# A change to a kernel

A Trainium2 kernel in Tile. Each change is traced through the code before it is run; then its result is given, and at the end why.

## The inputs

From the reference program:

~~~python
D_MODEL = 2048
BATCH = 1
SEQ = 256
DEPTH = 2
RMS_EPS = 1e-5
HEAD_DIM = 64
SWA_Q_HEADS = (D_MODEL // 2) // HEAD_DIM
SWA_GQA_RATIO = 4
SWA_KV_HEADS = SWA_Q_HEADS // SWA_GQA_RATIO
SWA_GROUP = SWA_Q_HEADS // SWA_KV_HEADS
WINDOW = 128
BLOCK = 128
MLSTM_HEADS = 4
MLSTM_V_DIM = (D_MODEL // 2) // MLSTM_HEADS
MLSTM_QK_DIM = MLSTM_V_DIM // 2
MLSTM_CHUNK = 128
GATE_SOFTCAP = 15.0
FOX_HEAD_DIM = 128
FOX_HEADS = D_MODEL // FOX_HEAD_DIM
FOX_BLOCK = 128
FFN_HIDDEN = -(-(8 * D_MODEL) // (3 * 256)) * 256
EVEN_SIZES = (SWA_Q_HEADS * HEAD_DIM, SWA_KV_HEADS * HEAD_DIM, SWA_KV_HEADS * HEAD_DIM,
              MLSTM_HEADS * MLSTM_QK_DIM, MLSTM_HEADS * MLSTM_QK_DIM,
              MLSTM_HEADS * MLSTM_V_DIM, MLSTM_HEADS * MLSTM_V_DIM,
              MLSTM_HEADS, MLSTM_HEADS)
EVEN_IN = sum(EVEN_SIZES)
EVEN_MIX = SWA_Q_HEADS * HEAD_DIM + MLSTM_HEADS * MLSTM_V_DIM
FOX_IN = sum(FOX_SIZES)
FOX_MIX = FOX_HEADS * FOX_HEAD_DIM
def setup_inputs(seed: int = 0) -> dict:
    key = jax.random.key(seed)
    ks = jax.random.split(key, 18)
    f32 = jnp.float32
    n_even = (DEPTH + 1) // 2
    n_odd = DEPTH // 2
    nrm = lambda k, shape, s: s * jax.random.normal(k, shape, f32)
    return {
        'x': nrm(ks[0], (BATCH, SEQ, D_MODEL), 1.0),
        'norm_mix': 1.0 + nrm(ks[1], (DEPTH, D_MODEL), 0.02),
        'norm_ffn': 1.0 + nrm(ks[2], (DEPTH, D_MODEL), 0.02),
        'norm_final': 1.0 + nrm(ks[3], (D_MODEL,), 0.02),
        'w_in_even': nrm(ks[4], (n_even, D_MODEL, EVEN_IN), D_MODEL ** -0.5),
        'w_out_even': nrm(ks[5], (n_even, EVEN_MIX, D_MODEL), EVEN_MIX ** -0.5),
        'swa_sinks': nrm(ks[6], (n_even, SWA_Q_HEADS), 0.5),
        'mlstm_b_i': nrm(ks[7], (n_even, MLSTM_HEADS), 0.1),
        'mlstm_b_f': jax.random.uniform(ks[8], (n_even, MLSTM_HEADS), f32, 3.0, 6.0),
        'mlstm_head_gain': 1.0 + nrm(ks[9], (n_even, MLSTM_HEADS * MLSTM_V_DIM), 0.02),
        'w_in_odd': nrm(ks[10], (n_odd, D_MODEL, FOX_IN), D_MODEL ** -0.5),
        'fox_b_f': jax.random.uniform(ks[11], (n_odd, FOX_HEADS), f32, 1.0, 4.0),
        'w_out_odd': nrm(ks[12], (n_odd, FOX_MIX, D_MODEL), FOX_MIX ** -0.5),
        'w_gate': nrm(ks[13], (DEPTH, D_MODEL, FFN_HIDDEN), D_MODEL ** -0.5),
        'w_up': nrm(ks[14], (DEPTH, D_MODEL, FFN_HIDDEN), D_MODEL ** -0.5),
        'w_down': nrm(ks[15], (DEPTH, FFN_HIDDEN, D_MODEL), FFN_HIDDEN ** -0.5),
    }
def setup_inputs(seed=0):
    import zlib
    import numpy as np
    out = dict(_drawn_inputs(seed))
    spreads = {}
    factors = {'norm_ffn': 2.854,
     'norm_final': 8.649,
     'swa_sinks': 2.866,
     'mlstm_b_i': 64.0,
     'mlstm_head_gain': 6.388}
    for name, (base, spread) in spreads.items():
        noise = np.random.default_rng([zlib.crc32(name.encode()), seed]).standard_normal(out[name].shape)
        drawn = base * np.exp(spread * noise) if base else spread * noise
        out[name] = __import__('jax').numpy.asarray(drawn.astype(out[name].dtype))
    for name, factor in factors.items():
        out[name] = (out[name] * factor).astype(out[name].dtype)
    return out
~~~

## The kernel

This version passes the check below. Parts that the changes do not touch are left out, as marked.

~~~python
from contextlib import ExitStack
import concourse.bass as bass
import concourse.tile as tile
from concourse import mybir
from concourse._compat import with_exitstack
F32 = mybir.dt.float32
BF16 = mybir.dt.bfloat16
F32R = mybir.dt.float32r
U16 = mybir.dt.uint16
AF = mybir.ActivationFunctionType
ALU = mybir.AluOpType
AX = mybir.AxisListType.X
PSUM = bass.MemoryType.PSUM
DRAM = bass.MemoryType.DRAM
P = 128
D = 2048
S = 256
NT = S // P
KT = D // P
FF = 5632
NB = 512
CK = 2
EPS = 1e-5
NEG = -1.0e30
SWA_H, HD, KVH = 16, 64, 4
ML_H, QK, VD = 4, 128, 256
FOX_H, FD = 16, 128
OFF_QS, OFF_KS = 0, 1024
OFF_QM, OFF_KM, OFF_VM, OFF_OM = 1536, 2048, 2560, 3584
CAP = 15.0
FILL = 16
WARM = 12
ORDER = ((0, 0), (0, 1), (1, 2), (0, 3), (1, 4), (0, 5), (1, 6), (0, 7))
DOWN = {
# ... lines 35 to 37 left out
DOWN_END = ((0, 0), (0, 1), (1, 2), (0, 3), (0, 5), (1, 4), (0, 6), (0, 7))
QK_ORDER = ((0, 0), (0, 1), (1, 2), (0, 4), (1, 3), (0, 5), (1, 6), (0, 7))
V_AT = 8
TURN_QK = (0, 1, 2, 3)
SCORES_AT = -1
HEAD_STEPS = ((0, 1), (0, 2), (0, 1, 3), (2, 1), (0, 3), (1, 2), (2, 3))
TURN_AT = (1, 2, 3, 5)
TURN_DOWN = (2, 3, 4, 6)
MID = 6
MID_DOWN = (4, 5, 5)
RAWS = 4
PARTS = (0, 3, 7, 11)
PASS = ((0, 1, 2, 3), (4, 5, 6), (7, 8, 9, 10))
DOWN_TURNED = ((0, 0), (0, 1), (1, 2), (0, 3), (1, 6), (0, 7), (1, 4), (0, 5))
def mixed_of(order):
    return [p for w, p in order if w]
# ... lines 54 to 74 left out
):
    nc = tc.nc
    sp_ = ctx.enter_context(tc.tile_pool(name="split", bufs=1))
    xh = sp_.tile([P, KT, S], F32R, name="xh")
    xl = sp_.tile([P, KT, S], F32R, name="xl")
    mh = sp_.tile([P, KT, S], F32R, name="mh")
    ml = sp_.tile([P, KT, S], F32R, name="ml")
    wp = ctx.enter_context(tc.tile_pool(name="wp", bufs=6))
    wr = ctx.enter_context(tc.tile_pool(name="wr", bufs=4))
    cp = ctx.enter_context(tc.tile_pool(name="cp", bufs=1))
    sm = ctx.enter_context(tc.tile_pool(name="sm", bufs=2))
    fill = ctx.enter_context(tc.tile_pool(name="fill", bufs=1)).tile([P, FILL], F32, name="fill")
    nc.gpsimd.memset(fill[:, 0:8], 0.0)
    pa = ctx.enter_context(tc.tile_pool(name="pa", bufs=4, space=PSUM))
    pm = ctx.enter_context(tc.tile_pool(name="pm", bufs=4, space=PSUM))
    dp = ctx.enter_context(tc.tile_pool(name="dp", bufs=1, space=DRAM))
    warm = cp.tile([P, 1], F32, name="warm")
# ... lines 92 to 94 left out
    gp = early.enter_context(tc.tile_pool(name="gp", bufs=1))
    xc = gp.tile([P, KT, S], F32, name="xc")
    gT = cp.tile([P, 4 * KT], F32, name="gT")
# ... lines 98 to 101 left out
    def load_raw(w, k0, c0, n, pool=wr, bufs=4):
        raw = pool.tile([P, CK, NB], F32, tag="raw", name="raw", bufs=bufs)
        load[0] = nc.sync.dma_start(
            raw[:, :, 0:n], w[k0 * P : (k0 + CK) * P, c0 : c0 + n].rearrange("(k p) n -> p k n", p=P)
        )
        return raw
    wi = w_in_even[0]
    h = cp.tile([P, NT, D], F32, name="h")
# ... lines 110 to 112 left out
    def load_first(k0):
        raw = wr.tile([P, CK, NB], F32, tag="raw", name="raw", bufs=4)
        for a in range(CK):
            k = k0 + a
            load[0] = nc.sync.dma_start(raw[:, a, :], wi[k * P : (k + 1) * P, OFF_KS : OFF_KS + NB])
        firsts.append(raw)
        ahead.append(raw)
# ... lines 120 to 125 left out
    ones = cp.tile([P, P], F32, name="ones")
    nc.gpsimd.memset(ones, 1.0)
    pw = pm.tile([P, 4, P], F32, tag="pm", name="pw")
    for i in range(WARM):
        nc.tensor.matmul(pw[:, i % 4, :], ones, ones, start=True, stop=True)
    ident = cp.tile([P, P], F32, name="ident")
# ... lines 132 to 135 left out
    upper = cp.tile([P, P], F32, name="upper")
# ... lines 137 to 139 left out
    mhalf = cp.tile([P, 8], F32, name="mhalf")
    nc.gpsimd.memset(mhalf, -0.5)
    bias_g = cp.tile([P, 8], F32, name="bias_g")
    sink = cp.tile([P, SWA_H], F32, name="sink")
    bias_f = cp.tile([P, FOX_H], F32, name="bias_f")
    def small_loads():
        nc.sync.dma_start(bias_g[:, 0:4], mlstm_b_i[0].partition_broadcast(P))
        nc.sync.dma_start(bias_g[:, 4:8], mlstm_b_f[0].partition_broadcast(P))
        nc.sync.dma_start(sink, swa_sinks[0].partition_broadcast(P))
        nc.sync.dma_start(bias_f, fox_b_f[0].partition_broadcast(P))
# ... lines 150 to 157 left out
    def load_chunk(w, k0, c0, n):
        raw = ahead.pop(0) if ahead else load_raw(w, k0, c0, n)
        return split_chunk(raw, n, CK if any(raw is f for f in firsts) else 1)
    def split_chunk(raw, n, parts=1):
        hi = wp.tile([P, CK, NB], F32R, tag="hi", name="hi")
        lo = wp.tile([P, CK, NB], F32R, tag="lo", name="lo")
# ... lines 164 to 176 left out
    def new_acc():
        return [pa.tile([P, NB], F32, tag="acc", name="acc") for _ in range(NT)]
    def run_due(todo, step):
        while todo and todo[0][0] <= step:
            with tc.issue_after(latest[0].ins):
                todo.pop(0)[1]()
    def gemm(acc, lhs, w, c0, n, k_from, k_to, k_all, skew=1, halves=None):
        k0 = k_from
        while k0 < k_to:
            last = k_to == k_all and k0 + skew * CK >= k_all
            chunks = [load_chunk(w, kc, c0, n) for kc in range(k0, k_all if last else k0 + CK, CK)]
            order = [(i, t) for i in range(len(chunks) * CK) for t in range(NT)]
            if last:
                order.sort(key=lambda it: it[1])
            order = [(i, t, acc[t], 0, n, 0) for i, t in order]
            if last and halves:
                head = [it for it in order if it[1] < NT - 1]
                end = [it[0] for it in order if it[1] == NT - 1]
                order = head + [
                    (i, NT - 1, half, a * n // 2, (a + 1) * n // 2, k0) for a, half in enumerate(halves) for i in end
                ]
            for i, t, bank_, c0_, c1_, begins in order:
                k = k0 + i
                hi, lo = (c[:, i % CK, c0_:c1_] for c in chunks[i // CK])
                ah, al = lhs(k)
                ts = slice(t * P, (t + 1) * P)
                o = bank_[:, 0 : c1_ - c0_]
                ends = k == k_all - 1 or bool(halves and t == NT - 1 and not last and k == k_all - skew * CK - 1)
                nc.tensor.matmul(o, ah[:, ts], hi, start=(k == begins), stop=False)
                nc.tensor.matmul(o, ah[:, ts], lo, start=False, stop=False)
                last_mm[0] = nc.tensor.matmul(o, al[:, ts], hi, start=False, stop=ends)
            k0 += len(chunks) * CK
    def x_of(k):
        return xh[:, k, :], xl[:, k, :]
    def m_of(k):
        return mh[:, k, :], ml[:, k, :]
    def project(w, c0, n):
        acc = new_acc()
        gemm(acc, x_of, w, c0, n, 0, KT, KT)
        return acc
    sums = {}
    def square_sum(key, n):
        if n == 0:
            sums[key] = sm.tile([P, NT, 4], F32, tag="ss", name="ss")
        for t in range(NT):
            junk = sm.tile([P, NB], BF16, tag="junk", name="junk", bufs=1)
            nc.scalar.activation(
                junk, h[:, t, n * NB : (n + 1) * NB], AF.Square, accum_out=sums[key][:, t, n : n + 1]
            )
    def rstd(key):
        tot = sm.tile([P, NT], F32, tag="tot", name="tot")
        nc.vector.reduce_sum(tot, sums[key], axis=AX)
        nc.vector.tensor_scalar(tot, tot, 1.0 / D, EPS, op0=ALU.mult, op1=ALU.add)
        r = sm.tile([P, NT], F32, tag="r", name="r")
        last_pow[0] = nc.gpsimd.tensor_tensor(out=r, in0=tot, in1=mhalf[:, 0:NT], op=ALU.pow)
        return r
    def sums_of(room, sh, sl, copies, full=None):
        if full is None:
            full = room.tmp([P, 2, NT, P], "full")
            copies(full.rearrange("p i t q -> p i (t q)"))
        s = room.tmp([P, 4, P], "s4")
        nc.vector.tensor_tensor(out=s[:, 0, :], in0=full[:, 0, 1, :], in1=full[:, 1, 1, :], op=ALU.add)
        nc.vector.tensor_tensor(out=s[:, 1, :], in0=s[:, 0, :], in1=full[:, 0, 0, :], op=ALU.subtract)
        nc.vector.tensor_tensor(out=s[:, 2, :], in0=full[:, 0, 0, :], in1=full[:, 0, 1, :], op=ALU.subtract)
        nc.vector.tensor_tensor(out=s[:, 3, :], in0=full[:, 1, 0, :], in1=s[:, 1, :], op=ALU.subtract)
        split_plain(sh, sl, s)
    def turn_planes(turned, flat):
        if len(turned) == 1:
            nc.sync.dma_start_transpose(turned[0], flat.rearrange("p b n -> p (b n)"))
            return
        for b in range(2):
            nc.sync.dma_start_transpose(turned[b], flat[:, b, :])
    def join_planes(cb, turned):
        for b in range(2):
            one = turned[b] if len(turned) == 2 else turned[0][:, 8 * b : 8 * b + 8, :]
            nc.scalar.copy(
                cb[:, :, b].rearrange("p (k t q) -> p k t q", k=4, t=NT), one.rearrange("p (t k) q -> p k t q", t=NT)
            )
    def turn_scaled(room, idx, n, extra=None):
        hu = h[:, :, n * NB : (n + 1) * NB].bitcast(U16).rearrange("p t (n b) -> p t n b", b=2)
        flat, turned, ct = room.turn_tiles(n % 2)
        for b in range(2):
            nc.scalar.copy(flat[:, b, :].rearrange("p (t n) -> p t n", t=NT), hu[:, :, :, b])
        def start():
            with tc.issue_after(load[0].ins):
                turn_planes(turned, flat)
        def join():
# ... lines 264 to 273 left out
            for half in range(2):
                pair = 2 * n + half
                if extra is None or pair not in mixed_of(ORDER):
                    continue
                m = mixed_of(ORDER).index(pair)
                def copies(full, half=half, pair=pair):
                    for i in range(2):
                        g = gT[:, idx * KT + 2 * pair + i : idx * KT + 2 * pair + i + 1]
                        nc.scalar.mul(full[:, i, :], cols[:, 2 * half + i, :], g)
                sums_of(room, extra[0][:, m, :, :], extra[1][:, m, :, :], copies)
        return start, join
    def split_plain(dst_h, dst_l, src):
        last_split[0] = nc.scalar.copy(dst_h, src)
        nc.vector.tensor_tensor(out=dst_l, in0=src, in1=dst_h.bitcast(F32), op=ALU.subtract)
    def add_out(acc, n):
        for t in range(NT):
            o = h[:, t, n * NB : (n + 1) * NB]
            nc.vector.tensor_tensor(out=o, in0=acc[t], in1=o, op=ALU.add)
    def transpose_many(dst, srcs, ps=(pm, "pm")):
        m = len(srcs)
        pt = ps[0].tile([P, 4, P], F32, tag=ps[1], name="ptm")
        for i, s_ in enumerate(srcs):
            nc.tensor.transpose(pt[:, i, :], s_, ident)
        nc.vector.tensor_copy(dst, pt[:, 0:m, :])
    def attention(sp, q_of, k_of, v_of, dv, scale, bias0, bias1, k_tile, sinks=None, negc=None, s=None, ps=((pm, "pm"), (pm, "pm")), flats=None):
        if s is None:
            whole = sp.tile([P, 4, 3 * P], F32, tag="s", name="s", bufs=2)
            s = [whole[:, a:4:2, :] for a in range(2)]
        for half in range(2):
            hs = slice(half, 4, 2)
            p0 = ps[half][0].tile([P, 2, P], F32, tag=ps[half][1], name="p0")
# ... lines 305 to 310 left out
            p1 = ps[half][0].tile([P, 2, S], F32, tag=ps[half][1], name="p1")
# ... lines 312 to 318 left out
        mx = sm.tile([P, NT, 4], F32, tag="mx", name="mx")
# ... lines 320 to 322 left out
        neg = sm.tile([P, NT, 4], F32, tag="neg", name="neg")
        den = sm.tile([P, NT, 4], F32, tag="den", name="den")
        if sinks is not None:
            sk = sinks[:, None, :].broadcast_to([P, NT, 4])
            nc.vector.tensor_tensor(out=mx, in0=mx, in1=sk, op=ALU.max)
            nc.vector.tensor_scalar(neg, mx, -1.0, None, op0=ALU.mult)
# ... lines 329 to 339 left out
        if sinks is not None:
            es = sm.tile([P, NT, 4], F32, tag="es", name="es")
# ... lines 342 to 344 left out
        rec = sm.tile([P, NT, 4], F32, tag="rec", name="rec")
        nc.vector.reciprocal(rec, den)
        for b in range(NT):
            for j in range(4):
                e = s[j % 2][:, j // 2, parts[b]]
                last_mul[0] = nc.vector.tensor_scalar(e, e, rec[:, b, j : j + 1], None, op0=ALU.mult)
        if sinks is None:
            t01 = sp.tile([P, 6, S], F32, tag="t01", name="t01", bufs=1)
        if flats:
            n = 6 * P
            fu = [f[:, 0:n].bitcast(U16) for f in flats]
            at = t01.rearrange("p g s -> p (g s)") if sinks is None else whole.rearrange("p j n -> p (j n)")
            tu = at.bitcast(U16).rearrange("p (h i q) -> p h i q", h=2, q=P)
            for half in range(2):
                su = s[half].bitcast(U16).rearrange("p j (n b) -> p j n b", b=2)
                for b in range(2):
                    to = fu[half][:, b * n : (b + 1) * n].rearrange("p (j n) -> p j n", j=2)
                    if sinks is None:
                        nc.scalar.copy(to, su[:, :, :, b])
                    else:
                        nc.scalar.copy(to, su[:, :, :, b])
            yield
            with tc.issue_after(load[0].ins):
                for half in range(2):
                    nc.sync.dma_start_transpose(tu[:, half, :, :], fu[half])
            yield
            for half in range(2):
                cb = fu[half].rearrange("p (n b) -> p n b", b=2)
                for b in range(2):
                    nc.scalar.copy(cb[:, :, b].rearrange("p (i q) -> p i q", q=P), tu[:, half, 6 * b : 6 * b + 6, :])
            joined = [f[:, 0:n].rearrange("p (j n) -> p j n", j=2) for f in flats]
            yield
            per = P // dv
            pool, tag = (pa, "acc") if sinks is None else (pm, "pm")
            for q in range(0, 4 // per, 2):
                po = pool.tile([P, 2, S], F32, tag=tag, name="po")
                for i in range(2):
                    for u in range(per):
# ... lines 383 to 385 left out
                        nc.tensor.matmul(o[:, P:S], v_of(j, 1), e[:, S : 3 * P], start=False, stop=True)
                ks = slice(k_tile + q, k_tile + q + 2)
                split_plain(mh[:, ks, :], ml[:, ks, :], po)
            return
        yield
        if sinks is None:
            t0, t1 = t01[:, 0:4, :], t01[:, 4:6, :].rearrange("p a (j q) -> p (a j) q", q=P)
        else:
            t0 = sp.tile([P, 4, S], F32, tag="t0", name="t0", bufs=1)
            t1 = sp.tile([P, 4, P], F32, tag="t1", name="t1", bufs=1)
        for half in range(2):
            pt = pm.tile([P, 2, S], F32, tag="pm", name="pp")
            for jj in range(2):
                j = 2 * half + jj
                for b in range(NT):
                    nc.tensor.transpose(pt[:, jj, b * P : (b + 1) * P], s[j % 2][:, j // 2, b * P : (b + 1) * P], ident)
            nc.scalar.copy(t0[:, 2 * half : 2 * half + 2, :], pt)
        pt = pm.tile([P, 4, P], F32, tag="pm", name="pp1")
        for j in range(4):
            nc.tensor.transpose(pt[:, j, :], s[j % 2][:, j // 2, 2 * P : 3 * P], ident)
        nc.vector.tensor_copy(t1, pt)
        def pv(po, j):
            nc.tensor.matmul(po, v_of(j, 0), t0[:, j, :], start=True, stop=False)
            nc.tensor.matmul(po[:, P : 2 * P], v_of(j, 1), t1[:, j, :], start=False, stop=True)
        yield
        per = P // dv
        for q in range(0, 4 // per, 2):
            po = pm.tile([P, 2, S], F32, tag="pm", name="po")
            for i in range(2):
                for u in range(per):
                    pv(po[u * dv : (u + 1) * dv, i, :], (q + i) * per + u)
            ks = slice(k_tile + q, k_tile + q + 2)
            split_plain(mh[:, ks, :], ml[:, ks, :], po)
    def run_next(pending):
        if pending:
            with tc.issue_after(latest[0].ins):
                pending.pop(0)()
    def out_proj(w, idx, key, extra, room, begun=None, lead=0):
        last = KT - 4
        pending = []
        if lead:
            second = [new_acc() for _ in range(2)]
            gemm(second[0], m_of, w, 2 * NB, NB, 0, lead, KT)
        for n0 in (0, 2):
            if n0 == 0 and begun:
                accs = begun
            else:
                accs = second if lead else [new_acc() for _ in range(2)]
            for i in range(2):
                if n0:
                    for k0 in range(0, last, 4):
                        if i or k0 >= lead:
                            gemm(accs[i], m_of, w, (n0 + i) * NB, NB, k0, k0 + 4, KT)
                        if (k0 or lead) if i else k0 >= lead:
                            run_next(pending)
                gemm(accs[i], m_of, w, (n0 + i) * NB, NB, last, KT, KT)
                add_out(accs[i], n0 + i)
                pending += turn_scaled(room, idx, n0 + i, extra)
# ... lines 444 to 447 left out
    def three(o, ah, al, hi, lo, start, stop):
        nc.tensor.matmul(o, ah, hi, start=start, stop=False)
        nc.tensor.matmul(o, ah, lo, start=False, stop=False)
        nc.tensor.matmul(o, al, hi, start=False, stop=stop)
    def bank(par, name):
        return pm.tile([P, NB], F32, tag="pm", name=name) if par else pa.tile([P, NB], F32, tag="acc", name=name)
    class Room:
        def __init__(self, pool, raws=RAWS, two=None):
            self.pool, self.raws, self.two_ = pool, raws, two
        def raw(self, m, w, k0, c0):
            if self.two_ and m == 0:
                return load_raw(w, k0, c0, NB)
            return load_raw(w, k0, c0, NB, self.pool, self.raws)
        def t4(self):
            return self.pool.tile([P, 2, NB], F32, tag="t4", name="t4", bufs=1)
        def two(self):
            if self.two_:
                self.two_.append(self.two_.pop(0))
                if self.two_[-1] is None:
                    return [wp.tile([P, CK, NB], F32R, tag=tag, name=tag) for tag in ("hi", "lo")]
                return self.two_[-1]
            return [self.pool.tile([P, 2, NB], F32R, tag=tag, name=tag, bufs=2) for tag in ("ht", "lt")]
        def c(self):
            return self.pool.tile([P, 4, NB], F32, tag="c", name="c", bufs=1)
        def tmp(self, shape, name):
            return self.pool.tile(shape, F32, tag="tmp", name=name, bufs=2)
        def turn_tiles(self, odd):
            if odd:
                a, b, ct = (self.pool.tile([P, 2 * NB], F32, tag="raw", name="turn", bufs=self.raws) for _ in range(3))
                flat = a.bitcast(U16).rearrange("p (b n) -> p b n", b=2)
                turned = [b.bitcast(U16).rearrange("p (i q) -> p i q", q=P)]
                return flat, turned, ct
            c = self.c()
            flat = c[:, 2:4, :].bitcast(U16).rearrange("p a n -> p (a n)").rearrange("p (b n) -> p b n", b=2)
            turned = [self.pool.tile([P, 8, P], U16, tag="tmp", name="turned", bufs=2) for _ in range(2)]
            return flat, turned, c[:, 0:2, :].rearrange("p a n -> p (a n)")
    class Inside(Room):
        def __init__(self, pool, raws, two, at):
            super().__init__(pool, raws, two)
            self.at, self.turn = at, 0
        def t4(self):
            return self.at[:, 1, 0 : 2 * NB].rearrange("p (a n) -> p a n", a=2)
        def c(self):
            return self.at[:, 0, :].rearrange("p (a n) -> p a n", a=4)
        def tmp(self, shape, name):
            self.turn = 1 - self.turn
            v = self.at[:, 1, (2 + self.turn) * NB : (3 + self.turn) * NB]
            if len(shape) == 2:
                return v
            if len(shape) == 3:
                return v.rearrange("p (a q) -> p a q", a=shape[1])
            return v.rearrange("p (i t q) -> p i t q", i=shape[1], t=shape[2])
    def sums_from(room, sh, sl, lhs, pair):
        full = room.tmp([P, 2, NT, P], "full")
        for i in range(2):
            a, b = lhs(2 * pair + i)
            nc.vector.tensor_tensor(
                out=full[:, i, :, :].rearrange("p t q -> p (t q)"), in0=a.bitcast(F32), in1=b.bitcast(F32), op=ALU.add
            )
        sums_of(room, sh, sl, None, full)
    def pair_group(room, par, lhs, sums, mats, order, todo=(), row=lambda k: k, late=None):
# ... lines 509 to 512 left out
        t0, t1 = slice(0, P), slice(P, 2 * P)
        for pos, (kind, pair) in enumerate(order):
# ... lines 515 to 535 left out
            with ExitStack() as held:
# ... lines 537 to 543 left out
                hu = wp.tile([P, CK, NB], F32R, tag="hi", name="hi")
                lu = wp.tile([P, CK, NB], F32R, tag="lo", name="lo")
# ... lines 546 to 572 left out
    def ffn(layer, fp, room, pending, sx, sd, key, idx_next=None, key_next=None, finish=None, then=None):
        r = rstd(key)
        def sums_x(pair):
            j = mixed_of(ORDER).index(pair)
            return sx[0][:, j, :, :], sx[1][:, j, :, :]
        par, todo = 0, list(zip(TURN_AT, pending))
        pending = []
        for part, (g0, g1) in enumerate(zip(PARTS, PARTS[1:])):
# ... lines 581 to 583 left out
            for g in PASS[part]:
# ... lines 585 to 600 left out
                turned = [fp.tile([P, 8, P], U16, tag="tmp", name="turned") for _ in range(2)]
# ... lines 602 to 623 left out
            def sums_d(pair):
                j = pair // 2 - 1
                return sd[0][:, j, :, :], sd[1][:, j, :, :]
            def close(acc, n):
                if not end:
                    add_out(acc, n)
                elif idx_next is None:
                    finish(acc, n, gf)
                else:
                    add_out(acc, n)
                    pending.extend(turn_scaled(room, idx_next, n))
                    if n < 2:
                        square_sum(key_next, n)
            gf = None
            wd = w_down[layer][4 * g0 * P : 4 * g1 * P, :]
            for n0 in (0, 2):
                if end and idx_next is None and n0 == 2:
                    for n in (2, 3):
                        acc = new_acc()
                        halves = [pm.tile([P, NB // 2], F32, tag="pm", name="half") for _ in range(2)] if n == 3 else None
# ... lines 644 to 662 left out
                if end and idx_next is None:
                    gf = [fp.tile([P, CK, NB], F32, tag="raw", name="gf", bufs=RAWS) for _ in range(2)]
# ... lines 665 to 677 left out
    def close_layer(layer, w_out, idx, key, begun=None, **rest):
        with tc.tile_pool(name=f"fp{layer}", bufs=2) as fp:
            nd = max(len(mixed_of(o)) for o in DOWN.values())
            sd = [fp.tile([P, nd, 4, P], F32R, name=f"sd{i}", bufs=1) for i in range(2)]
            room = Room(fp)
            pending = out_proj(w_out, idx, key, sx, room, begun, 0 if layer else 4)
            ffn(layer, fp, room, pending, sx, sd, key, **rest)
    def free_halves():
        return [[m[:, k : k + 4, :].rearrange("p (a b) s -> p a (b s)", a=2) for m in (mh, ml)] for k in (8, 12)]
    def fold(plain, c, scales):
        for m in range(2):
            for t in range(NT):
                o, f = c[:, 2 * m + t, :], scales[m][:, t : t + 1]
                nc.scalar.mul(o, o, f)
                nc.vector.scalar_tensor_tensor(out=o, in0=plain[m][t], scalar=f, in1=o, op0=ALU.mult, op1=ALU.add)
    acc0 = new_acc()
    for k0, k1 in ((0, 2), (2, 4), (4, 6), (6, 8), (8, 12), (12, 16)):
        with ExitStack() as order:
# ... lines 696 to 699 left out
        for k in range(k0, k1):
# ... lines 701 to 703 left out
            )
        gemm(acc0, x_of, wi, OFF_KS, NB, k0, k1, KT)
        if k0 == 8:
            with tc.issue_after(load[0].ins):
                nc.sync.dma_start(xc[:, 12:16, :], xt[:, 12:16, :])
    early.close()
    acc1 = new_acc()
    for n in range(4):
        gemm(acc1, x_of, wi, OFF_QS, NB, 4 * n, 4 * n + 4, KT)
        if n == 3:
            with tc.issue_after(load[0].ins):
# ... lines 715 to 719 left out
    with tc.tile_pool(name="ev", bufs=1) as ev:
        dist = ev.tile([P, S], F32, name="dist")
# ... lines 722 to 728 left out
        gain = ev.tile([P, ML_H * VD], F32, name="gain")
        with tc.issue_after(last_pow[0].ins):
            nc.gpsimd.dma_start(gain, mlstm_head_gain[0].partition_broadcast(P))
        def natural(sp, acc, n, name, scale=r):
            t_ = sp.tile([P, NT, n], F32, tag=name, name=name)
            for t in range(NT):
                nc.scalar.mul(t_[:, t, :], acc[t][:, 0:n], scale[:, t : t + 1])
            return t_
        og = ev.tile([P, NT, ML_H * VD], F32, name="og")
        def gate_out(acc, c0, n):
            for t in range(NT):
                o = og[:, t, c0 : c0 + n]
                nc.scalar.activation(o, acc[t][:, 0:n], AF.Sigmoid, scale=r[:, t : t + 1])
                nc.gpsimd.tensor_tensor(out=o, in0=o, in1=gain[:, c0 : c0 + n], op=ALU.mult)
        with tc.tile_pool(name="sw", bufs=1) as sw:
            nk = KVH * HD
            kd = sw.tile([P, NT, KVH, 2, HD], F32, name="kd")
            vs = sw.tile([P, NT, nk], F32, name="vs")
# ... lines 747 to 753 left out
            ks = sw.tile([P, KVH, S], F32, name="ks")
            def turned(dst, src):
                whole = dst.rearrange("p g s -> p (g s)").bitcast(U16)
                flat = whole.rearrange("p (b n) -> p b n", b=2)
                su = src.bitcast(U16)
                for b in range(2):
                    nc.scalar.copy(flat[:, b, :], su.rearrange("p (n b) -> p n b", b=2)[:, :, b])
                room_ = su.rearrange("p (b i q) -> p b i q", b=2, q=P)
                with tc.issue_after(load[0].ins):
                    turn_planes([room_[:, b, :, :] for b in range(2)], flat)
                cb = whole.rearrange("p (n b) -> p n b", b=2)
                for b in range(2):
                    nc.scalar.copy(
                        cb[:, :, b].rearrange("p (g t q) -> p g t q", g=4, t=NT),
                        room_[:, b, :, :].rearrange("p (t g) q -> p g t q", t=NT),
                    )
                return dst
            turned(ks, kd.rearrange("p t g a d -> p (t g a d)"))
            def queries(qn):
                return turned(sw.tile([P, 4, S], F32, tag="qt", name="qt", bufs=1), qn.rearrange("p t n -> p (t n)"))
            def flats_of(g):
                if g not in (1,):
                    return None
                at = (h[:, 0, 0 : 2 * NB], h[:, 0, 2 * NB : 4 * NB]) if g % 2 else (h[:, 1, 0 : 2 * NB], h[:, 1, 2 * NB : 4 * NB])
                return at
            def swa(g, qall):
                qt = qall[:, (g % 2) * 2 : (g % 2) * 2 + 2, :]
                bias = sw.tile([P, 4, S], F32, tag="alibi", name="bias", bufs=2)
                for j in range(4):
                    slope = 2.0 ** (-8.0 * (4 * g + j + 1) / SWA_H)
                    nc.gpsimd.tensor_scalar(bias[:, j, :], dist, -slope, 1.0, op0=ALU.mult, op1=ALU.mult)
                def half_of(j):
                    return slice((j % 2) * HD, (j % 2 + 1) * HD)
                yield from attention(
                    sw,
                    lambda j, b: qt[half_of(j), j // 2, b * P : (b + 1) * P],
                    lambda j: ks[half_of(j), g, :],
                    lambda j, b: vs[:, b, g * HD : (g + 1) * HD],
                    HD,
                    HD**-0.5,
                    bias[:, :, P : 2 * P],
                    bias,
                    2 * g,
                    sinks=sink[:, 4 * g : 4 * g + 4],
                    flats=flats_of(g),
                )
            qn = natural(sw, acc1, NB, "qn")
            qall = queries(qn)
            zero, one = swa(0, qall), swa(1, qall)
            next(zero)
            next(one)
            qacc = new_acc()
            gemm(qacc, x_of, wi, OFF_QS + NB, NB, 0, 8, KT)
            gemm(qacc, x_of, wi, OFF_QS + NB, NB, 8, 12, KT)
            next(one)
            gemm(qacc, x_of, wi, OFF_QS + NB, NB, 12, KT, KT)
            next(zero)
            next(zero, None)
            qn = natural(sw, qacc, NB, "qn")
            qall = queries(qn)
            tacc, oacc = new_acc(), new_acc()
            c_t, c_o = OFF_OM + 768, OFF_OM + NB
            gemm(tacc, x_of, wi, c_t, 264, 0, 4, KT)
            next(one)
            next(one, None)
            two, three_ = swa(2, qall), swa(3, qall)
            next(two)
            next(three_)
            gemm(tacc, x_of, wi, c_t, 264, 4, KT, KT)
            gemm(oacc, x_of, wi, c_o, 256, 0, 4, KT)
            next(two)
            gemm(oacc, x_of, wi, c_o, 256, 4, 8, KT)
            next(two, None)
            gemm(oacc, x_of, wi, c_o, 256, 8, KT, KT)
            acc = tacc
            gates = ev.tile([P, NT, 8], F32, name="gates")
            for t in range(NT):
# ... lines 831 to 837 left out
            nlf = ev.tile([P, NT, 4], F32, name="nlf")
# ... lines 839 to 841 left out
            with tc.issue_after(ln_.ins):
                gate_out(oacc, NB, 256)
            oacc = new_acc()
            gemm(oacc, x_of, wi, OFF_OM, NB, 0, 4, KT)
            next(three_)
            gemm(oacc, x_of, wi, OFF_OM, NB, 4, 6, KT)
            next(three_, None)
            pu = pm.tile([P, NB], F32, tag="pm", name="pu")
            for c in range(NT):
# ... lines 851 to 854 left out
            ut = ev.tile([4, 2 * P + 1], F32, name="ut")
            nc.vector.tensor_copy(ut, pu[0:4, 0 : 2 * P + 1])
            mt = ev.tile([4, S], F32, name="mt")
            edge = ev.tile([4, 42], F32, name="edge")[:, 0:2]
# ... lines 859 to 865 left out
            )
            gemm(oacc, x_of, wi, OFF_OM, NB, 6, 10, KT)
        pn = pm.tile([P, NB], F32, tag="pm", name="pn")
        for c in range(NT):
# ... lines 870 to 874 left out
        nat = ev.tile([P, 3, NT, 4], F32, name="nat")
        nc.vector.tensor_copy(nat.rearrange("p a c h -> p (a c h)"), pn[:, 0:24])
        un = ev.tile([P, NT, 4], F32, name="un")
        nc.vector.tensor_tensor(out=un, in0=ig, in1=nat[:, 0, :, :], op=ALU.add)
        ex = ev.tile([P, 4, 4], F32, name="ex")
# ... lines 880 to 882 left out
        nc.scalar.activation(ex, ex, AF.Exp)
        gemm(oacc, x_of, wi, OFF_OM, NB, 10, 14, KT)
        scratch_m = dp.tile([ML_H, S], F32, name="scratch_m")
        nc.gpsimd.dma_start(scratch_m, mt)
        with tc.tile_pool(name="mp", bufs=1) as mp:
            s0 = [mp.tile([P, len(mixed_of(QK_ORDER)), 4, P], F32R, name=f"s0{i}") for i in range(2)]
            dt_ = mp.tile([P, ML_H, NT, P], F32, name="dt_")
            qmt, kmt = (mp.tile([P, ML_H, S], F32, name=nm) for nm in ("qmt", "kmt"))
            ce = mp.tile([P, ML_H, VD + 1], F32, name="ce")
            ve = mp.tile([P, NT, ML_H, VD + 1], F32, name="ve")
# ... lines 893 to 904 left out
            for j, pair in enumerate(mixed_of(QK_ORDER)):
                sums_from(room, s0[0][:, j, :, :], s0[1][:, j, :, :], x_of, pair)
            def sums_m(pair):
                j = mixed_of(QK_ORDER).index(pair)
                return s0[0][:, j, :, :], s0[1][:, j, :, :]
            gemm(oacc, x_of, wi, OFF_OM, NB, 14, KT, KT)
            gate_out(oacc, 0, NB)
            rq = sm.tile([P, NT], F32, tag="rq", name="rq")
            nc.vector.tensor_scalar(rq, r, QK**-0.5, None, op0=ALU.mult)
            plain, c = pair_group(room, 1, x_of, sums_m, [(wi, OFF_QM), (wi, OFF_KM)], QK_ORDER)
            fold(plain, c, (rq, r))
            qm, km = c[:, 0:2, :], c[:, 2:4, :]
# ... lines 917 to 920 left out
            ):
                whole = dst.rearrange("p g s -> p (g s)").bitcast(U16)
                flat = whole.rearrange("p (b n) -> p b n", b=2)
                turned = room_[:, 0 : 2 * NB].bitcast(U16).rearrange("p (b i q) -> p b i q", b=2, q=P)
                for b in range(2):
                    nc.scalar.copy(flat[:, b, :].rearrange("p (t n) -> p t n", t=NT), cu[:, 2 * m : 2 * m + 2, :, b])
                def start(flat=flat, turned=turned):
                    with tc.issue_after(load[0].ins):
                        turn_planes([turned[:, b, :, :] for b in range(2)], flat)
                def join(whole=whole, turned=turned):
                    cb = whole.rearrange("p (n b) -> p n b", b=2)
                    for b in range(2):
                        nc.scalar.copy(
                            cb[:, :, b].rearrange("p (g t q) -> p g t q", g=4, t=NT),
                            turned[:, b, :, :].rearrange("p (t g) q -> p g t q", t=NT),
                        )
                starts.append(start)
                joins.append(join)
            qsc = mp.tile([P, ML_H, QK], F32, name="qsc")
            kw = mp.tile([P, ML_H, QK], F32, name="kw")
# ... lines 941 to 944 left out
            qst = mp.tile([P, ML_H, P], F32, name="qst")
            def mlstm(hh):
                pc = bank(0, "pc")
                nc.tensor.matmul(pc[:, 0 : VD + 1], kw[:, hh, :], ve[:, 0, hh, :], start=True, stop=True)
                nc.vector.tensor_copy(ce[:, hh, :], pc[:, 0 : VD + 1])
                yield
                hv = mp.tile([P, NT, VD], F32, tag="hv", name="hv", bufs=2)
                st = sm.tile([P, 4, NT], F32, tag="st", name="st")
                for c in range(NT):
# ... lines 954 to 964 left out
                    junk = sm.tile([P, NB], BF16, tag="junk", name="junk", bufs=1)
# ... lines 966 to 1021 left out
            def fill_in(count):
                for _ in range(count):
                    if fillers:
                        m, k = fillers.pop(0)
                        gemm(begun0[m], m_of, w_out_even[0], m * NB, NB, k, k + 2, KT)
            fill_in(1)
            for c in range(NT):
                pq = pa.tile([P, ML_H, P], F32, tag="acc", name="pq")
# ... lines 1030 to 1041 left out
    late = ctx.enter_context(tc.tile_pool(name="late", bufs=1))
    sx = [late.tile([P, len(mixed_of(ORDER)), 4, P], F32R, name=f"sx{i}") for i in range(2)]
    wi1 = w_in_odd[0]
    VT = 2 * FD
# ... lines 1046 to 1048 left out
    FIRST_ODD = [(0, 0, NB, k) for k in range(0, 8, 2)] + [(1, 14 * FD, VT + FOX_H, k) for k in range(0, 8, 2)]
    FIRST_ODD += [(0, 0, NB, k) for k in (8, 10)]
    def first_values(pending):
        for acc, c0, n, k0 in FIRST_ODD:
            gemm((vacc0, tacc1)[acc], x_of, wi1, c_v + c0, n, k0, k0 + 2, KT)
            if (acc, k0) == (0, 10):
                with tc.issue_after(latest[0].ins):
                    square_sum("m1", 2)
                    square_sum("m1", 3)
            if (acc, k0) in ((0, 4), (0, 6), (1, 4), (0, 10)):
                run_next(pending)
    close_layer(0, w_out_even[0], 2, "f0", begun=begun0, idx_next=1, key_next="m1", then=first_values)
    r1 = rstd("m1")
    with tc.tile_pool(name="od", bufs=1) as od:
        def nat1(acc, n, name, bufs=1):
            t_ = od.tile([P, NT, n], F32, tag=name, name=name, bufs=bufs)
            for t in range(NT):
                nc.scalar.mul(t_[:, t, :], acc[t][:, 0:n], r1[:, t : t + 1])
            return t_
# ... lines 1068 to 1071 left out
        fg = od.tile([P, NT, FOX_H], F32, name="fg")
# ... lines 1073 to 1082 left out
        nl = od.tile([P, NT, FOX_H], F32, name="nl")
# ... lines 1084 to 1093 left out
        def sums_q(pair):
            j = mixed.index(pair)
            return sx[0][:, j, :, :], sx[1][:, j, :, :]
        pc = pm.tile([P, NB], F32, tag="pm", name="pcf")
# ... lines 1098 to 1100 left out
        negc = od.tile([P, NT, FOX_H], F32, name="negc")
        nc.vector.tensor_copy(negc.rearrange("p t h -> p (t h)"), pc[:, 0 : 2 * FOX_H])
        pr = pm.tile([P, NB], F32, tag="pm", name="prf")
# ... lines 1104 to 1106 left out
        negct = od.tile([FOX_H, S], F32, name="negct")
        nc.vector.tensor_copy(negct, pr[0:FOX_H, 0:S])
        scratch = dp.tile([FOX_H, S], F32, name="scratch")
        nc.gpsimd.dma_start(scratch, negct)
        last_join = [None]
        def turn_heads(c, places):
            cu = c.bitcast(U16).rearrange("p a (n b) -> p a n b", b=2)
            heads, starts, joins = [], [], []
            for m, turned in enumerate(places):
                a = od.tile([P, 4, S], F32, tag=("qt", "kt")[m], name="heads", bufs=2)
# ... lines 1117 to 1120 left out
                def start(flat=flat, turned=turned):
                    with tc.issue_after(load[0].ins):
                        turn_planes(turned, flat)
                def join(au=au, turned=turned):
                    cb = au.rearrange("p (n b) -> p n b", b=2)
                    for b in range(2):
                        last_join[0] = nc.scalar.copy(
                            cb[:, :, b].rearrange("p (g t q) -> p g t q", g=4, t=NT),
                            turned[b].rearrange("p (t g) q -> p g t q", t=NT),
                        )
# ... lines 1131 to 1134 left out
        def place(tile_):
            v = tile_.bitcast(U16)
            return [v[:, b * 2 * NB : (b + 1) * 2 * NB].rearrange("p (i q) -> p i q", q=P) for b in range(2)]
        def small_places():
            return [od.tile([P, 8, P], U16, tag="tmp", name="turned", bufs=2) for _ in range(2)]
        def attend(i, heads, s, ps, flats=None):
            qt, kt = heads
            cb1 = od.tile([P, 4, S], F32, tag="cb1", name="cb1", bufs=1)
            nc.gpsimd.dma_start(cb1, scratch[4 * i : 4 * i + 4, :].partition_broadcast(P))
            cb0 = od.tile([P, 4, P], F32, tag="cb0", name="cb0", bufs=1)
# ... lines 1145 to 1149 left out
            def v_of(j, b):
                if i == 3 and j >= 2:
                    return vtail[:, b, (j - 2) * FD : (j - 1) * FD]
                return vn[:, b, j * FD : (j + 1) * FD]
# ... lines 1154 to 1168 left out
        def begin(m, k0, k1):
            gemm(begun[m], m_of, w_out_odd[0], m * NB, NB, k0, k1, KT)
        begun = {}
        todo, heads = [], None
        for i in range(4):
# ... lines 1174 to 1178 left out
            if i == 0:
                t0 = od.tile([P, 6, S], F32, tag="t01", name="turn0", bufs=1)[:, 0:4, :]
# ... lines 1181 to 1185 left out
            spare = [
                od.tile([P, CK, NB], F32, tag="raw", name="s", bufs=2)
# ... lines 1188 to 1195 left out
            def values(k0, k1):
                gemm(vacc, x_of, wi1, c_v + i * NB, w, k0, k1, KT)
# ... lines 1198 to 1220 left out
            def values_of(i=i, gen=gen, vacc=vacc):
                next(gen, None)
                vns[i] = nat1(vacc, NB, "vn")
# ... lines 1224 to 1238 left out
    fs = cp.tile([P, NT, 5], F32, name="fs")
    ft = cp.tile([P, 3, NT], F32, name="ft")
    def finish(acc, n, gf, halves=None):
        gn_ = gf[n // CK][:, n % CK, :]
        for t in range(NT):
# ... lines 1244 to 1248 left out
            for a in range(pieces):
# ... lines 1250 to 1252 left out
                junk = sm.tile([P, NB], BF16, tag="junk", name="junk", bufs=1)
# ... lines 1254 to 1276 left out
_INS = [
# ... lines 1278 to 1294 left out
_OUTS = [((1, S, D), "float32")]
def kernel(**inputs):
# ... lines 1297 to 1307 left out
    for name in _INS:
        a = _np.ascontiguousarray(inputs[name])
        arrays[f"in_{name}_dram"] = a
        args.append(
            nc.dram_tensor(f"in_{name}_dram", a.shape, _mybir.dt.from_np(a.dtype), kind="ExternalInput").ap()
        )
    for i, (shape, dtype) in enumerate(_OUTS):
        dt = _mybir.dt.from_np(_np.dtype(dtype))
        args.append(nc.dram_tensor(f"out_{i}_dram", shape, dt, kind="ExternalOutput").ap())
# ... lines 1317 to 1321 left out
~~~

## The check

Each version is built for the chip and then run in the instruction-level simulator with its race detector on. The run must end, and the outputs must be finite and agree with the reference within bounds. A version can fail by a data race, a semaphore race, a deadlock, NaN or inf, wrong values, a read of memory that it has not written, or a refusal by the build. The simulator fills memory that was never written with NaN and refuses most reads of bytes that still belong to an earlier tile. Tile gives a tile its slot at its first write; tiles of one tag take their slots in the order in which the code first writes them, while other ready work may be reordered; a deadlock over slots is found when the kernel is built.

## Change 1, to the kernel above

~~~diff
--- before.py
+++ after.py
@@ -348,21 +348,24 @@
             for j in range(4):
                 e = s[j % 2][:, j // 2, parts[b]]
                 last_mul[0] = nc.vector.tensor_scalar(e, e, rec[:, b, j : j + 1], None, op0=ALU.mult)
+        wide = sinks is None or k_tile < 4
         if sinks is None:
             t01 = sp.tile([P, 6, S], F32, tag="t01", name="t01", bufs=1)
         if flats:
             n = 6 * P
             fu = [f[:, 0:n].bitcast(U16) for f in flats]
-            at = t01.rearrange("p g s -> p (g s)") if sinks is None else whole.rearrange("p j n -> p (j n)")
+            if wide and sinks is not None:
+                t01 = sp.tile([P, 6, S], F32, tag="t01", name="t01", bufs=1)
+            at = (t01.rearrange("p g s -> p (g s)") if wide else whole.rearrange("p j n -> p (j n)"))
             tu = at.bitcast(U16).rearrange("p (h i q) -> p h i q", h=2, q=P)
             for half in range(2):
                 su = s[half].bitcast(U16).rearrange("p j (n b) -> p j n b", b=2)
                 for b in range(2):
                     to = fu[half][:, b * n : (b + 1) * n].rearrange("p (j n) -> p j n", j=2)
-                    if sinks is None:
+                    if sinks is None or k_tile >= 4:
                         nc.scalar.copy(to, su[:, :, :, b])
                     else:
-                        nc.scalar.copy(to, su[:, :, :, b])
+                        nc.vector.tensor_copy(to, su[:, :, :, b])
             yield
             with tc.issue_after(load[0].ins):
                 for half in range(2):
@@ -391,8 +394,8 @@
         if sinks is None:
             t0, t1 = t01[:, 0:4, :], t01[:, 4:6, :].rearrange("p a (j q) -> p (a j) q", q=P)
         else:
-            t0 = sp.tile([P, 4, S], F32, tag="t0", name="t0", bufs=1)
-            t1 = sp.tile([P, 4, P], F32, tag="t1", name="t1", bufs=1)
+            t01 = sp.tile([P, 6, S], F32, tag="t01", name="t01", bufs=1)
+            t0, t1 = t01[:, 0:4, :], t01[:, 4:6, :].rearrange("p a (j q) -> p (a j) q", q=P)
         for half in range(2):
             pt = pm.tile([P, 2, S], F32, tag="pm", name="pp")
             for jj in range(2):
@@ -772,7 +775,7 @@
             def queries(qn):
                 return turned(sw.tile([P, 4, S], F32, tag="qt", name="qt", bufs=1), qn.rearrange("p t n -> p (t n)"))
             def flats_of(g):
-                if g not in (1,):
+                if g not in (0, 1, 2, 3):
                     return None
                 at = (h[:, 0, 0 : 2 * NB], h[:, 0, 2 * NB : 4 * NB]) if g % 2 else (h[:, 1, 0 : 2 * NB], h[:, 1, 2 * NB : 4 * NB])
                 return at
@@ -802,29 +805,29 @@
             zero, one = swa(0, qall), swa(1, qall)
             next(zero)
             next(one)
-            qacc = new_acc()
-            gemm(qacc, x_of, wi, OFF_QS + NB, NB, 0, 8, KT)
-            gemm(qacc, x_of, wi, OFF_QS + NB, NB, 8, 12, KT)
-            next(one)
-            gemm(qacc, x_of, wi, OFF_QS + NB, NB, 12, KT, KT)
-            next(zero)
-            next(zero, None)
+            qacc = project(wi, OFF_QS + NB, NB)
             qn = natural(sw, qacc, NB, "qn")
             qall = queries(qn)
             tacc, oacc = new_acc(), new_acc()
             c_t, c_o = OFF_OM + 768, OFF_OM + NB
+            two, three_ = swa(2, qall), swa(3, qall)
             gemm(tacc, x_of, wi, c_t, 264, 0, 4, KT)
+            next(zero)
+            gemm(tacc, x_of, wi, c_t, 264, 4, 8, KT)
+            next(zero)
             next(one)
-            next(one, None)
-            two, three_ = swa(2, qall), swa(3, qall)
             next(two)
             next(three_)
-            gemm(tacc, x_of, wi, c_t, 264, 4, KT, KT)
+            gemm(tacc, x_of, wi, c_t, 264, 8, KT, KT)
+            next(zero, None)
+            next(one)
             gemm(oacc, x_of, wi, c_o, 256, 0, 4, KT)
+            next(one, None)
             next(two)
             gemm(oacc, x_of, wi, c_o, 256, 4, 8, KT)
+            next(two)
+            gemm(oacc, x_of, wi, c_o, 256, 8, KT, KT)
             next(two, None)
-            gemm(oacc, x_of, wi, c_o, 256, 8, KT, KT)
             acc = tacc
             gates = ev.tile([P, NT, 8], F32, name="gates")
             for t in range(NT):
@@ -842,6 +845,7 @@
             with tc.issue_after(ln_.ins):
                 gate_out(oacc, NB, 256)
             oacc = new_acc()
+            next(three_)
             gemm(oacc, x_of, wi, OFF_OM, NB, 0, 4, KT)
             next(three_)
             gemm(oacc, x_of, wi, OFF_OM, NB, 4, 6, KT)
~~~

### Trace

1. Hunks in order.
 - `attention`, first part: adds `wide`. A flats call with sinks and `k_tile < 4` (g = 0, 1) takes a `t01` tile [P,6,S] (tag `t01`, one buffer) as the transpose target `tu`. For g = 2, 3 `tu` stays on `whole`. The plane copies move to VectorE for g = 0, 1.
 - `attention`, path without flats: `t0`/`t1` become views of `t01`.
 - `flats_of`: all four groups now get flats. Even g uses `h[:, 1, ...]`, odd g uses `h[:, 0, ...]`.
 - Schedule: `project` replaces the three `qacc` gemms, and the `next` calls for `zero`, `one`, `two`, `three_` are reordered around the `tacc`/`oacc` gemms.
 - One `next(three_)` is added before the `OFF_OM` gemm.

2. Yield counts. A flats generator has three printed yields: after the plane copies, after the transposing DMAs, and after the join; then `po` and `return`. Four calls are needed, if the left-out lines of `attention` yield nothing. The passing code called `one` four times and `zero` three times, which fits that reading. After the change, `zero`, `one`, `two` and `three_` each get four calls, the fourth with `None`. The counts agree.

3. Space. In `sw`, `t0` (4·256·4 = 4096 bytes) plus `t1` (4·128·4 = 2048) become `t01` (6·256·4 = 6144). The sum is unchanged, so nothing grows.

4. Legality of the VectorE copy. `nc.vector.tensor_copy(to, su[:, :, :, b])` moves U16 from SBUF to SBUF, with a stride of 2 on the source. The Trainium skill lets a 2-byte operand start at any multiple of 2 bytes, so `b = 1` is legal. `to` is [P,2,384] and the source is [P,2,384]. Closed.

5. Does `t01`, with one buffer, deadlock? Its first write by `zero` is the DMA in `zero`'s second call, and its last read is the join in `zero`'s third call. `one` first writes its `t01` in `one`'s second call, placed after `zero`'s third. `two` and `three_` take no `t01`. The slot passes in code order, closed by `next(zero)` standing before the mid-block `next(one)`.

6. Does tag `s`, two buffers, hold? `zero` and `one` occupy both. For them `tu` is in `t01`, so the last reads of `s` are the plane copies in their first calls. `two` and `three_` write `s` afterwards. Closed. `qt` (one buffer) is rewritten by the second `queries` only after the first scores of `zero` and `one` are emitted, so that closes too.

7. PSUM. `qacc` takes two `acc` slots and is drained by `natural`; then `tacc` and `oacc` take two each, four in all. Sinks attention puts `po` in `pm`, and each `po` is drained by `split_plain`. No new holder of `acc` appears.

8. Is each pair of `h` regions free when it is reused? Group 0 and group 2 both get `h[:, 1, 0:2*NB]` and `h[:, 1, 2*NB:4*NB]`; groups 1 and 3 both get the `h[:, 0, ...]` pair. A region is live from the plane copies of the first call (`to = fu[half]...`) through the DMA read and the join write, up to the `po` matmuls, since `joined = [f[:, 0:n]... for f in flats]` is a view of the same bytes. The line binding `e` in the flats `po` loop is left out, but `joined` is the only thing that path makes for it; the shape fits (2 × 384 columns, with `e[:, S : 3 * P]`).

9. Order of calls on `h[:, 1]`, as emitted:
 - `next(zero)`: VectorE writes `zero`'s planes.
 - after `tacc` 0..4, `next(zero)`: the DMA reads the planes into `t01`.
 - after `tacc` 4..8, `next(zero)`: the join writes `zero`'s transposed fp32 probabilities into `h[:, 1]`.
 - `next(one)`, then `next(two)`: `two`'s first call writes its own planes into the same first 768 words of each flat.
 - after `tacc` 8..16, `next(zero, None)`: the `po` matmuls of group 0 read `joined` from `h[:, 1]`.
 So `two` overwrites group 0's joined probabilities before they are read. Tile keeps order by bytes: `two`'s copies follow the join (write after write), and the `po` matmuls follow `two`'s copies (read after write). That makes the bad read ordered, not a race, and the same on every schedule.

10. The odd pair fails as well. `next(one)` issues the DMA, `next(three_)` writes `three_`'s planes into `h[:, 0]`, then the next `next(one)` writes `one`'s joined words over them. Group 1's `po` gets its right data, but the added `next(three_)` later transposes group 1's joined words as if they were group 3's byte planes. Group 2 stays intact: only reads touch `h[:, 1]` between its copies and its DMA.

11. What does group 0 then multiply? Per half, `two` leaves U16 plane 0 in half-words 0..767 and plane 1 in 768..1535. As fp32, `joined[:, 0, :]` (words 0..383) is all plane 0. Each word is two low mantissa halves of neighbouring probabilities, the odd column's half on top. For unmasked entries, after `e * rec`, those 16 bits are close to uniform. The fp32 exponent is bits 14..7 of the upper half, so about 1 word in 256 has exponent 255, which is NaN in nearly every case. `joined[:, 1, :]` holds pairs of high halves, finite values.

12. How many such words? There are 128 partitions × 384 words × 2 halves, about 98,000; leaving out masked zeros, roughly half, near 49,000, remain. Dividing by 256 gives on the order of 190 NaN patterns. ALiBi for heads 8..11 has slopes of 2^-4.5 and less over a window of 128, so the unmasked probabilities do not broadly underflow. The remaining words include magnitudes up to 1e38, whose sums may overflow too.

13. Where does it go? `o` contracts over 128 key partitions, so one NaN word spoils its query column across the head's 64 output rows. `split_plain(mh[:, ks, :], ml[:, ks, :], po)` stores it, `out_proj` contracts over all of `mh`, and `add_out` puts it into the residual for that token. Nothing printed removes it.

14. Uninitialised reads? `two`'s planes fill all 1536 half-words of the view that `zero` reads. Closed.

15. Weighing. Space, slots, yields and operand legality close. The certain fault is the reuse of `h[:, 1]` by group 2 before group 0's last matmuls, met first; the reuse of `h[:, 0]` by group 3 inside group 1's turn comes second. Plain wrong values would be the milder reading, but raw low mantissa halves read as fp32 contain NaN patterns in numbers. The forecast is NaN or inf on the way into `mh`, and from there in the output.

Verdict before the run: it produces NaN or inf (chance of passing: 3 in 100).

### Result

The version produced NaN or inf.

~~~text
NonfiniteError: h_98 has 55 nan elements, 0.1678466796875%
~~~

## Trying a fix

Step 9 found it: `two` overwrites `zero`'s `joined` in `h[:, 1]`. The message's total, 55 / 0.001678466796875 = 32768 = 128 × 256, likely is one `e` operand; step 11 explains its NaN. Step 10's `three_` slip in `h[:, 0]` needs the same cure: finish first, then reuse.

~~~diff
--- before.py
+++ after.py
@@ -817,11 +817,11 @@
             next(zero)
             next(one)
+            next(zero, None)
             next(two)
-            next(three_)
             gemm(tacc, x_of, wi, c_t, 264, 8, KT, KT)
-            next(zero, None)
             next(one)
             gemm(oacc, x_of, wi, c_o, 256, 0, 4, KT)
             next(one, None)
+            next(three_)
             next(two)
             gemm(oacc, x_of, wi, c_o, 256, 4, 8, KT)
~~~

Each `po` now reads its flats before the next group of the same parity writes them. All four generators keep four calls, no tile is added, and `t01` still passes from `zero` to `one` after the join. New orderings of `pm` and `s` carry a small slot risk, and left-out lines may hide a later fault. The reordering should pass. Chance of passing: 88 in 100.

The patched version passed the check.

The run confirms that the overwrite caused the NaN; it was not run on a chip. That `e` was the operand remains a guess at a left-out line. No run tested the `three_` half of the patch alone. The patch cures both reuses by order. It gives up the early `next(three_)` and the `tacc` 8..16 gemm before group 0's `po`. `flats_of` could instead return `None` for groups 2 and 3, at the cost of part of the change; each of those generators then has two printed yields, so one plain `next` of each must go, or its third call raises `StopIteration`. That variant was not run.

## Why change 1 failed

The rule comes from the code: groups of the same parity share storage, since `flats_of` gives them the same two regions of `h`, and `joined` is only a view of them, live until the `po` matmuls. Before the change `if g not in (1,)` gave flats to group 1 alone, so its regions had no second borrower among the groups. The overwrite is ordered, so a chip would compute the same garbage (not run).

The trace in hindsight. Steps 8 and 9 decided it: one pair of `h` regions, and group 2's copies emitted between group 0's join and its matmuls. Both hold.

Recounted: four calls per generator in the failing version and in the patched version; 98304 words over both halves, about 192 NaN patterns if half are unmasked, and about 64 in one 128 × 256 operand.

Steps 2 and 8 rested on left-out lines of `attention`: further yields and the binding of `e`. The size in the message fits the latter. The second fault, in step 10, is absent from the patched version, where `next(three_)` follows `next(one, None)`. The failing run stopped without showing it.

To carry over. When interleaved generators borrow the same scratch regions, list each borrower's first write and last read of each region in the order of the `next` calls, and check that the next borrower's first write comes after the last read. Tile orders such accesses but does not stop a borrower from overwriting live data in a shared tile.
